# A change to a kernel

A Trainium2 kernel in Tile. Each change is traced through the code before it is run; then its result is given, and at the end why.

## The inputs

From the reference program:

~~~python
D_MODEL = 2048
BATCH = 1
SEQ = 256
DEPTH = 2
DEC_BATCH = 1
DEC_SEQ = 32
PAST_LEN = 256
CHUNK = 64
Q_BLOCK = 128
N_MIXERS = 2
N_RG = (DEPTH + 1) // 2
N_ATTN = DEPTH // 2
D_RNN = D_MODEL
RG_BLOCKS = 16
RG_BLK = D_RNN // RG_BLOCKS
RG_CONV_W = 4
RG_C = 8.0
N_HEADS = 8
HEAD_DIM = D_MODEL // (2 * N_HEADS)
D_ATT = 2 * N_HEADS * HEAD_DIM
D_FF = 5632
FFN_CONV_W = 3
EPS = 1e-6
NEG_INF = -1e30
kernel_name = "hybrid_rglru_diffattn_convffn_stream_step"
_drawn_inputs = setup_inputs
def setup_inputs(seed: int = 0) -> dict:
    key = jax.random.key(seed)
    ks = jax.random.split(key, 32)
    f32 = jnp.float32
    nrm = lambda k, shape, s: jax.random.normal(k, shape, f32) * s
    u_lam = jax.random.uniform(ks[13], (N_RG, D_RNN), f32, minval=0.9, maxval=0.999)
    return {
        "x_prompt": nrm(ks[0], (BATCH, SEQ, D_MODEL), 1.0),
        "x_sample": nrm(ks[1], (DEC_BATCH, DEC_SEQ, D_MODEL), 1.0),
        "state_rglru_conv": nrm(ks[2], (N_RG, DEC_BATCH, RG_CONV_W - 1, D_RNN), 1.0),
        "state_rglru_h": nrm(ks[3], (N_RG, DEC_BATCH, D_RNN), 0.5),
        "cache_attn_k": nrm(ks[4], (N_ATTN, DEC_BATCH, PAST_LEN, 2 * N_HEADS, HEAD_DIM), 1.0),
        "cache_attn_v": nrm(ks[5], (N_ATTN, DEC_BATCH, PAST_LEN, N_HEADS, 2 * HEAD_DIM), 1.0),
        "state_ffn_conv": nrm(ks[6], (DEPTH, DEC_BATCH, FFN_CONV_W - 1, 2 * D_FF), 1.0),
        "rg_norm": 1.0 + nrm(ks[7], (N_RG, D_MODEL), 0.02),
        "rg_w_in": nrm(ks[8], (N_RG, D_MODEL, 2 * D_RNN), D_MODEL ** -0.5),
        "rg_conv_w": nrm(ks[9], (N_RG, RG_CONV_W, D_RNN), RG_CONV_W ** -0.5),
        "rg_conv_b": nrm(ks[10], (N_RG, D_RNN), 0.01),
        "rg_gate_w": nrm(ks[11], (N_RG, RG_BLOCKS, RG_BLK, 2 * RG_BLK), RG_BLK ** -0.5),
        "rg_gate_b": nrm(ks[12], (N_RG, RG_BLOCKS, 2 * RG_BLK), 0.01),
        "rg_log_lambda": jnp.log(u_lam) - jnp.log1p(-u_lam),
        "rg_w_out": nrm(ks[14], (N_RG, D_RNN, D_MODEL), D_RNN ** -0.5),
        "at_norm": 1.0 + nrm(ks[15], (N_ATTN, D_MODEL), 0.02),
        "at_w_qkv": nrm(ks[16], (N_ATTN, D_MODEL, 3 * D_ATT), D_MODEL ** -0.5),
        "at_lambda": nrm(ks[17], (N_ATTN, 4, HEAD_DIM), 0.1),
        "at_subln": 1.0 + nrm(ks[18], (N_ATTN, 2 * HEAD_DIM), 0.02),
        "at_w_out": nrm(ks[19], (N_ATTN, D_ATT, D_MODEL), D_ATT ** -0.5),
        "ffn_norm": 1.0 + nrm(ks[20], (DEPTH, D_MODEL), 0.02),
        "ffn_w_up": nrm(ks[21], (DEPTH, D_MODEL, 2 * D_FF), D_MODEL ** -0.5),
        "ffn_conv_w": nrm(ks[22], (DEPTH, FFN_CONV_W, 2 * D_FF), FFN_CONV_W ** -0.5),
        "ffn_conv_b": nrm(ks[23], (DEPTH, 2 * D_FF), 0.01),
        "ffn_w_down": nrm(ks[24], (DEPTH, D_FF, D_MODEL), D_FF ** -0.5),
        "final_norm": 1.0 + nrm(ks[25], (D_MODEL,), 0.02),
    }
def setup_inputs(seed=0):
    import zlib
    import numpy as np
    out = dict(_drawn_inputs(seed))
    spreads = {}
    factors = {'rg_gate_b': 8.0,
     'at_norm': 2.732,
     'at_subln': 5.736,
     'ffn_conv_b': 4.666,
     'final_norm': 2.722}
    for name, (base, spread) in spreads.items():
        noise = np.random.default_rng([zlib.crc32(name.encode()), seed]).standard_normal(out[name].shape)
        drawn = base * np.exp(spread * noise) if base else spread * noise
        out[name] = __import__('jax').numpy.asarray(drawn.astype(out[name].dtype))
    for name, factor in factors.items():
        out[name] = (out[name] * factor).astype(out[name].dtype)
    return out
~~~

## The kernel

This version passes the check below.

~~~python
import math
from contextlib import ExitStack
import numpy as np
import concourse.bacc as bacc
import concourse.bass as bass
import concourse.tile as tile
from concourse import bass_utils, mybir
from concourse.masks import make_identity
F32 = mybir.dt.float32
F32R = mybir.dt.float32r
I32 = mybir.dt.int32
AF = mybir.ActivationFunctionType
OP = mybir.AluOpType
AX = mybir.AxisListType
P = 128
D = 2048
NS, NP = 32, 256
T = NS + NP
KC = D // P
DFF = 5632
NF = DFF // P
HALF = NF // 2
NH = 8
EPS = 1e-6
NEG = -1e30
LAM0 = 0.8 - 0.6 * math.exp(-0.3 * 1)
SCALE = 128.0 ** -0.5
REC_W = 296
REC_N = 292
REC_P = 36
UP_W = 292
UP_N = 290
UP_P = 34
RG_COLS = {}
FF_COLS = {}
def _cols(table, parts):
    off = 0
    for name, n in parts:
        table[name] = (off, n)
        off += n
    return off
N_RG = _cols(RG_COLS, [("norm", KC), ("cw", 4 * KC), ("cb", KC), ("gb", 2 * KC), ("ll", KC),
                       ("h0", KC), ("hist", 3 * KC), ("an", KC), ("sub", 2), ("fin", KC)])
N_FF = _cols(FF_COLS, [("n0", KC), ("n1", KC)]
             + [(f"{k}{l}", n * 2 * NF) for l in range(2) for k, n in (("w", 3), ("b", 1), ("h", 2))])
class Stream:
    def __init__(self):
        self.units = []
        self.pending = []
        self.done = set()
        self.seq = 0
    def at(self, due, fn):
        self.pending.append((due, self.seq, fn))
        self.seq += 1
    def chain(self, base, *stages):
        if stages:
            lag, fn = stages[0]
            def run():
                fn()
                self.chain(base, *stages[1:])
            self.at(base + lag, run)
    def run_due(self, now):
        while True:
            ready = [e for e in self.pending if e[0] <= now]
            if not ready:
                return
            e = min(ready, key=lambda a: (a[0], a[1]))
            self.pending.remove(e)
            e[2]()
    def force(self, keys):
        while any(k not in self.done for k in keys):
            e = min(self.pending, key=lambda a: (a[0], a[1]))
            self.pending.remove(e)
            e[2]()
def trunk(ctx, tc, d, prefetch=5, ahead=3):
    nc = tc.nc
    S = Stream()
    const = ctx.enter_context(tc.tile_pool(name="const", bufs=1))
    main = ctx.enter_context(tc.tile_pool(name="main", bufs=1))
    wpool = ctx.enter_context(tc.tile_pool(name="wpool", bufs=4))
    com = ctx.enter_context(tc.tile_pool(name="com", bufs=2))
    pacc = ctx.enter_context(tc.tile_pool(name="pacc", bufs=4, space=bass.MemoryType.PSUM))
    psS = ctx.enter_context(tc.tile_pool(name="psS", bufs=1, space=bass.MemoryType.PSUM))
    psA = ctx.enter_context(tc.tile_pool(name="psA", bufs=2, space=bass.MemoryType.PSUM))
    x = [main.tile([P, T], F32, tag=f"x{c}", name=f"x{c}") for c in range(KC)]
    xh = [main.tile([P, T], F32R, tag=f"xh{c}", name=f"xh{c}") for c in range(KC)]
    xl = [main.tile([P, T], F32R, tag=f"xl{c}", name=f"xl{c}") for c in range(KC)]
    Hh = [main.tile([P, T], F32R, tag=f"Hh{c}", name=f"Hh{c}") for c in range(KC)]
    Hl = [main.tile([P, T], F32R, tag=f"Hl{c}", name=f"Hl{c}") for c in range(KC)]
    crg = const.tile([P, N_RG], F32, tag="crg", name="crg")
    cff = const.tile([P, N_FF], F32, tag="cff", name="cff")
    ones = const.tile([P, P], F32, tag="ones", name="ones")
    ident = const.tile([P, P], F32, tag="ident", name="ident")
    lam = const.tile([P, 4], F32, tag="lam", name="lam")
    spc = const.tile([P, 6, KC], F32, tag="spc", name="spc")
    subc = const.tile([P, 2], F32, tag="subc", name="subc")
    st_conv = const.tile([P, KC, 2, 3], F32, tag="st_conv", name="st_conv")
    st_h = const.tile([P, KC, 2], F32, tag="st_h", name="st_h")
    st_ff = const.tile([P, 2 * NF, 2, 2], F32, tag="st_ff", name="st_ff")
    def rg(name, i, n=1):
        o = RG_COLS[name][0] + i
        return crg[:, o:o + n]
    def ff(name, i, n=1):
        o = FF_COLS[name][0] + i
        return cff[:, o:o + n]
    def r32(t):
        return t.bitcast(F32)
    def split(hi, lo, src):
        nc.scalar.activation(hi, src, AF.Copy)
        nc.vector.tensor_sub(lo, src, r32(hi))
    def norm_hi(c, gcol):
        nc.scalar.activation(xh[c], x[c], AF.Copy, scale=gcol)
    def norm_lo(c, gcol, key):
        nc.vector.scalar_tensor_tensor(xl[c], x[c], gcol, r32(xh[c]), op0=OP.mult, op1=OP.subtract)
        S.done.add((key, c))
    acc_box = {}
    def norm_sq(c):
        sq = com.tile([P, T], F32, tag="sq", name="sq", bufs=3)
        nc.scalar.activation(sq, x[c], AF.Square)
        if c == 0:
            acc_box["a"] = com.tile([P, T], F32, tag="ssq", name="ssq", bufs=1)
            nc.gpsimd.tensor_copy(acc_box["a"], sq)
        elif c == KC - 1:
            acc_box["b"] = sq
        else:
            nc.gpsimd.tensor_add(acc_box["a"], acc_box["a"], sq)
    def rsqrt_steps(total, n, tag, bufs):
        v = com.tile([P, T], F32, tag="nv", name="nv", bufs=1)
        z = com.tile([P, T], F32, tag="nz", name="nz", bufs=1)
        y = com.tile([P, T], F32, tag=tag, name=tag, bufs=bufs)
        def guess():
            nc.vector.tensor_scalar(v, total, 1.0 / n, EPS, op0=OP.mult, op1=OP.add)
            nc.vector.tensor_scalar(y.bitcast(I32), v.bitcast(I32), -0.5, float(0x5F3759DF),
                                    op0=OP.mult, op1=OP.add)
        def cubic():
            nc.vector.tensor_mul(z, y, y)
            nc.vector.tensor_mul(z, z, v)
            nc.vector.scalar_tensor_tensor(z, z, -10.0 / 3.0, z, op0=OP.add, op1=OP.mult)
            nc.vector.scalar_tensor_tensor(y, z, 5.0, y, op0=OP.add, op1=OP.mult)
        def newton():
            nc.vector.tensor_mul(z, y, y)
            nc.vector.scalar_tensor_tensor(z, z, -0.5 * (3.0 / 8.0) ** 3, v, op0=OP.mult, op1=OP.mult)
            nc.vector.scalar_tensor_tensor(y, z, 1.5 * 3.0 / 8.0, y, op0=OP.add, op1=OP.mult)
        return y, guess, cubic, newton
    def rsqrt_row(total, n, tag, bufs):
        y, *steps = rsqrt_steps(total, n, tag, bufs)
        for f in steps:
            f()
        return y
    rb_box = {}
    def norm_row(key):
        ps = psA.tile([P, 512], F32, tag="A", name="ssq_ps")
        nc.tensor.matmul(ps[:, :T], ones, acc_box["a"], start=True, stop=False)
        nc.tensor.matmul(ps[:, :T], ones, acc_box["b"], start=False, stop=True)
        rb_box["r"] = rsqrt_row(ps[:, :T], D, "rb", 1)
        S.done.add((key, "r"))
    def evac_scaled(dst, ps, key):
        S.force([(key, "r")])
        nc.vector.tensor_mul(dst, ps, rb_box["r"][:, :ps.shape[-1]])
    def tile_units(src, m, k0, cuts, hi, lo, need, done, bank=None):
        st = {"ps": None, "bank": bank}
        out = []
        n = sum(cuts)
        a = 0
        for w in cuts:
            ks = list(range(a, a + w))
            out.append(dict(src=src[m, :, (k0 + a) * P:(k0 + a + w) * P], ks=ks, hi=hi, lo=lo, st=st,
                            first=a == 0, last=a + w == n, need=[need(k) for k in ks], done=done,
                            pre=None))
            a += w
        return out
    def phase(tiles, group):
        out = []
        head, rest = tiles[:group], tiles[group:]
        for i in range(max(len(t) for t in head)):
            for t in head:
                if i < len(t):
                    out.append(t[i])
        for t in rest:
            out += t
        S.units += out
        return out
    def residual_done(m, gcol, key, final):
        def done(i, ps):
            def s1():
                nc.vector.tensor_add(x[m], x[m], ps[:, :T])
                if final is None:
                    return
                if final:
                    norm_sq(m)
                    nc.scalar.activation(x[m], x[m], AF.Copy, scale=gcol)
                    S.done.add((key, m))
                    return
                norm_hi(m, gcol)
                norm_sq(m)
                S.at(i + 2, lambda: norm_lo(m, gcol, key))
            S.at(i + 1, s1)
            if final is not None and m == KC - 1:
                S.at(i + 3, lambda: norm_row(key))
        return done
    rgp_cm = tc.tile_pool(name="rgp", bufs=2)
    rgp = rgp_cm.__enter__()
    pools = {"rg": (rgp_cm, rgp)}
    recbuf = [rgp.tile([P, REC_W], F32, tag=f"rec{i}", name=f"rec{i}", bufs=1) for i in range(2)]
    lamb = rgp.tile([P, 4, P], F32, tag="lamb", name="lamb", bufs=1)
    rgs = {}
    gws = {}
    def gate_weights_load(n):
        raw = rgp.tile([P, 256], F32, tag="gwr", name="gwr")
        nc.sync.dma_start(raw, d["w_gate"][n])
        gws[n] = raw
    def gate_weights_split(n):
        hi = rgp.tile([P, 256], F32R, tag="gwh", name="gwh")
        lo = rgp.tile([P, 256], F32R, tag="gwl", name="gwl")
        split(hi, lo, gws[n])
        gws[n] = (hi, lo)
    def rec_done(n):
        def done(i, ps):
            buf = recbuf[n % 2]
            e = rgs[n] = {}
            k = n % 2
            def s1():
                gate_weights_load(n)
                nc.gpsimd.tensor_copy(buf[:, 0:3], rg("hist", 3 * n, 3))
                S.force([("n0", "r")])
                rb = rb_box["r"]
                nc.vector.tensor_mul(buf[:, 3:35], ps[:, 0:NS], rb[:, 0:NS])
                nc.vector.tensor_mul(buf[:, 39:295], ps[:, NS:T], rb[:, NS:T])
                e["xc"] = rgp.tile([P, REC_N], F32, tag="xc", name="xc", bufs=4)
                nc.scalar.activation(e["xc"], buf[:, 0:REC_N], AF.Identity,
                                     scale=rg("cw", n), bias=rg("cb", n))
                nc.gpsimd.tensor_copy(st_conv[:, n, 0, :], buf[:, 292:295])
                nc.gpsimd.tensor_copy(st_conv[:, n, 1, :], buf[:, 32:35])
            def s2():
                for t in range(1, 4):
                    nc.vector.scalar_tensor_tensor(e["xc"], buf[:, t:t + REC_N], rg("cw", t * KC + n),
                                                   e["xc"], op0=OP.mult, op1=OP.add)
            def s3():
                e["h"] = rgp.tile([P, REC_N], F32R, tag="xch", name="xch")
                nc.scalar.activation(e["h"], e["xc"], AF.Copy)
                gate_weights_split(n)
            def s4():
                e["l"] = rgp.tile([P, REC_N], F32R, tag="xcl", name="xcl")
                nc.vector.tensor_sub(e["l"], e["xc"], r32(e["h"]))
            def s6():
                gp = psS.tile([P, 2, 512], F32, tag="S", name="gate_ps")
                e["gp"] = gp
                wh, wl = gws[n]
                for j in range(2):
                    c0 = j * P
                    o = gp[:, j, :REC_N]
                    nc.tensor.matmul(o, wh[:, c0:c0 + P], e["h"], start=True, stop=False)
                    nc.tensor.matmul(o, wh[:, c0:c0 + P], e["l"], start=False, stop=False)
                    nc.tensor.matmul(o, wl[:, c0:c0 + P], e["h"], start=False, stop=True)
            def s7():
                gp = e["gp"]
                r = rgp.tile([P, REC_N], F32, tag="r", name="r", bufs=2)
                e["i"] = rgp.tile([P, REC_N], F32, tag="ip", name="ip", bufs=4)
                nc.scalar.activation(r, gp[:, 0, :REC_N], AF.Sigmoid, bias=rg("gb", 2 * n))
                nc.scalar.activation(e["i"], gp[:, 1, :REC_N], AF.Sigmoid, bias=rg("gb", 2 * n + 1))
                e["t"] = rgp.tile([P, REC_N], F32, tag="t", name="t", bufs=4)
                nc.scalar.activation(e["t"], r, AF.Tanh, scale=spc[:, 0, n:n + 1])
                e["q"] = rgp.tile([P, REC_N], F32, tag="q", name="q", bufs=2)
                nc.scalar.activation(e["q"], e["t"], AF.Copy, bias=1.0)
                nc.gpsimd.tensor_mul(e["i"], e["i"], e["xc"])
            def s8():
                nc.vector.reciprocal(e["q"], e["q"])
                nc.gpsimd.tensor_mul(e["i"], e["i"], e["q"])
            def s9():
                e["a"] = rgp.tile([P, REC_N], F32, tag="a", name="a", bufs=4)
                nc.scalar.activation(e["a"], e["q"], AF.Copy, scale=2.0, bias=-1.0)
            stages = [(1, s1), (2, s2), (3, s3), (4, s4), (6, s6), (7, s7), (8, s8), (9, s9)]
            if k == 1:
                def s10():
                    for q in (n - 1, n):
                        u = rgs[q]
                        nc.scalar.activation(u["t"], u["t"], AF.Sqrt, scale=4.0)
                        nc.gpsimd.tensor_mul(u["i"], u["i"], u["t"])
                def s11(q):
                    def f():
                        u = rgs[q]
                        u["hs"] = rgp.tile([P, T], F32, tag="hs", name="hs", bufs=4)
                        nc.vector.tensor_tensor_scan(u["hs"][:, 0:NS], u["a"][:, 0:NS], u["i"][:, 0:NS],
                                                     rg("h0", q), op0=OP.mult, op1=OP.add)
                        nc.vector.tensor_tensor_scan(u["hs"][:, NS:T], u["a"][:, REC_P:REC_N],
                                                     u["i"][:, REC_P:REC_N], 0.0,
                                                     op0=OP.mult, op1=OP.add)
                        nc.gpsimd.tensor_copy(st_h[:, q, :], u["hs"][:, NS - 1:T:NP])
                        S.done.add(("hs", q))
                    return f
                stages += [(10, s10), (11, s11(n - 1)), (12, s11(n))]
            S.chain(i, *stages)
        return done
    def gate_done(n):
        def done(i, ps):
            e = {}
            k = n % 2
            def s1():
                e["y"] = rgp.tile([P, T], F32, tag="y", name="y", bufs=4)
                evac_scaled(e["y"], ps[:, :T], "n0")
            def s2():
                nc.scalar.activation(e["y"], e["y"], AF.Gelu_apprx_tanh)
            def s3():
                S.force([("hs", n)])
                nc.gpsimd.tensor_mul(e["y"], e["y"], rgs[n]["hs"])
            def s4():
                nc.scalar.activation(Hh[n], e["y"], AF.Copy)
            def s5():
                nc.vector.tensor_sub(Hl[n], e["y"], r32(Hh[n]))
                S.done.add(("H0", n))
            w = 0 if k else 2
            S.chain(i, (1, s1), (2 + w, s2), (3 + w, s3), (4 + w, s4), (5 + w, s5))
        return done
    ffx = {}
    def up_done(l, half, j, branch, pair):
        def done(i, ps):
            f = branch * NF + half * HALF + j
            key = f"n{2 * l + 1}"
            def s1():
                buf = pair.setdefault(("buf", branch), ffx["buf"][ffx["n"] % 3])
                ffx["n"] += 1
                nc.gpsimd.tensor_copy(buf[:, 0:2], ff(f"h{l}", 2 * f, 2))
                S.force([(key, "r")])
                rb = rb_box["r"]
                nc.vector.tensor_mul(buf[:, 2:34], ps[:, 0:NS], rb[:, 0:NS])
                nc.vector.tensor_mul(buf[:, 36:292], ps[:, NS:T], rb[:, NS:T])
                c = pair[branch] = ffx["pool"].tile([P, UP_N], F32, tag=f"c{branch}", name="c")
                nc.scalar.activation(c, buf[:, 0:UP_N], AF.Identity,
                                     scale=ff(f"w{l}", f), bias=ff(f"b{l}", f))
                nc.gpsimd.tensor_copy(st_ff[:, f, 0, :], buf[:, 290:292])
                nc.gpsimd.tensor_copy(st_ff[:, f, 1, :], buf[:, 32:34])
            def s2():
                c, buf = pair[branch], pair[("buf", branch)]
                for t in range(1, 3):
                    nc.vector.scalar_tensor_tensor(c, buf[:, t:t + UP_N], ff(f"w{l}", t * 2 * NF + f), c,
                                                   op0=OP.mult, op1=OP.add)
            def s3():
                nc.scalar.activation(pair[0], pair[0], AF.Gelu_apprx_tanh)
            def s3b():
                h = pair["h"] = ffx["pool"].tile([P, T], F32, tag="h", name="h")
                g, u = pair[0], pair[1]
                nc.vector.tensor_mul(h[:, 0:NS], g[:, 0:NS], u[:, 0:NS])
                nc.vector.tensor_mul(h[:, NS:T], g[:, UP_P:UP_N], u[:, UP_P:UP_N])
                nc.scalar.activation(ffx["h"][j], h, AF.Copy)
            def s4():
                nc.vector.tensor_sub(ffx["l"][j], pair["h"], r32(ffx["h"][j]))
                S.done.add((("up", l, half), j))
            if branch == 0:
                S.chain(i, (1, s1), (2, s2), (3, s3))
            else:
                S.chain(i, (1, s1), (2, s2), (3, s3b), (4, s4))
        return done
    at = {}
    def head_cache_load(h):
        p = at["pool"]
        kr = p.tile([P, 2, NP], F32, tag="kr", name="kr", bufs=1)
        vr = p.tile([P, 2, NP], F32, tag="vr", name="vr", bufs=1)
        nc.sync.dma_start(kr, d["cache_k"][h])
        nc.sync.dma_start(vr, d["cache_v"][h])
        at[("cr", h)] = (kr, vr)
    def head_cache_split(h, nm):
        p = at["pool"]
        w = T if nm == "k" else NP
        hi = p.tile([P, 2, w], F32R, tag=f"c{nm}h", name="ch", bufs=1)
        lo = p.tile([P, 2, w], F32R, tag=f"c{nm}l", name="cl", bufs=1)
        split(hi[:, :, 0:NP], lo[:, :, 0:NP], at[("cr", h)][nm == "v"])
        at[("c" + nm, h)] = (hi, lo)
    def qk_done(h, which, j):
        def done(i, ps):
            e = {}
            def s1():
                if which == "q" and j == 0:
                    head_cache_load(h)
                p = at["pool"]
                e["f"] = p.tile([P, T], F32, tag="qkf", name="qkf", bufs=3)
                evac_scaled(e["f"], ps[:, :T], "n2")
                e["h"] = p.tile([P, T], F32R, tag=f"{which}h{j}", name="qkh", bufs=1)
                nc.scalar.activation(e["h"], e["f"], AF.Copy)
            def s2():
                p = at["pool"]
                e["l"] = p.tile([P, T], F32R, tag=f"{which}l{j}", name="qkl", bufs=1)
                nc.vector.tensor_sub(e["l"], e["f"], r32(e["h"]))
                at[(which, h, j)] = (e["h"], e["l"])
                if which == "k":
                    ckh, ckl = at[("ck", h)]
                    nc.scalar.activation(ckh[:, j, NP:T], e["f"][:, 0:NS], AF.Copy)
                    nc.vector.tensor_sub(ckl[:, j, NP:T], e["f"][:, 0:NS], r32(ckh)[:, j, NP:T])
                if which == "q" and j == 1:
                    head_cache_split(h, "k")
            S.chain(i, (1, s1), (2, s2))
            if which == "k":
                S.at(i + 3, lambda: nc.sync.dma_start(d["o_k"][2 * h + j], e["f"]))
                if j == 1:
                    lags = (5, 6, 8, 11, 12) if h < NH - 1 else (4, 5, 6, 8, 9)
                    S.chain(i, *[(t, lambda f=f: f(h)) for t, f in
                                 zip(lags, (scores, softmax, combine, probs_t, probs_lo))])
                    S.at(i + 3, lambda: head_cache_split(h, "v"))
        return done
    def mm3(o, a, b, start=True, stop=True):
        (ah, al), (bh, bl) = a, b
        nc.tensor.matmul(o, ah, bh, start=start, stop=False)
        nc.tensor.matmul(o, ah, bl, start=False, stop=False)
        nc.tensor.matmul(o, al, bh, start=False, stop=stop)
    def cut(pair, *sl):
        return tuple(t[sl] for t in pair)
    def scores(h):
        al = slice(None)
        sp = psS.tile([P, 2, 512], F32, tag="S", name="sc_ps")
        at[("sp", h)] = sp
        at[("ss", h)] = []
        for j in range(2):
            q, k = at[("q", h, j)], at[("k", h, j)]
            mm3(sp[:, j, 0:128], cut(q, al, slice(32, 160)), cut(k, al, slice(32, 160)))
            mm3(sp[:, j, 128:384], cut(q, al, slice(160, 288)), cut(k, al, slice(32, 288)))
            ss = psA.tile([P, 512], F32, tag="A", name="ss_ps")
            ck = cut(at[("ck", h)], al, j)
            mm3(ss[:, 0:T], cut(q, al, slice(0, 128)), ck)
            at[("ss", h)].append(ss)
        nc.vector.memset(sp[0:64, :, 64:128], NEG)
        nc.vector.memset(sp[0:64, :, 320:384], NEG)
    def softmax(h):
        p = at["pool"]
        sp, ss = at[("sp", h)], at[("ss", h)]
        mx = p.tile([P, 6], F32, tag="mx", name="mx")
        sm = p.tile([P, 6], F32, tag="sm", name="sm")
        mxs = p.tile([P, 2], F32, tag="mxs", name="mxs")
        sms = p.tile([P, 2], F32, tag="sms", name="sms")
        nc.vector.tensor_reduce(mx[:, 0:2], sp[:, :, 0:128], axis=AX.X, op=OP.max)
        nc.vector.tensor_reduce(mx[:, 2:4], sp[:, :, 128:384], axis=AX.X, op=OP.max)
        nc.vector.tensor_scalar(mx[:, 0:4], mx[:, 0:4], -SCALE, None, op0=OP.mult)
        for j in range(2):
            nc.vector.tensor_reduce(mxs[0:NS, j:j + 1], ss[j][0:NS, 0:T], axis=AX.X, op=OP.max)
        nc.vector.tensor_scalar(mxs[0:NS], mxs[0:NS], -SCALE, None, op0=OP.mult)
        pp = p.tile([P, 2, 384], F32, tag="pp", name="pp", bufs=1)
        pps = p.tile([P, 2, T], F32, tag="pps", name="pps", bufs=1)
        for b, (lo, hi) in enumerate(((0, 128), (128, 384))):
            for j in range(2):
                c = 2 * b + j
                nc.scalar.activation(pp[:, j, lo:hi], sp[:, j, lo:hi], AF.Exp, scale=SCALE,
                                     bias=mx[:, c:c + 1], accum_out=sm[:, c:c + 1])
        for j in range(2):
            nc.scalar.activation(pps[0:NS, j, :], ss[j][0:NS, 0:T], AF.Exp, scale=SCALE,
                                 bias=mxs[0:NS, j:j + 1], accum_out=sms[0:NS, j:j + 1])
        at[("p", h)] = (pp, pps, sm, sms)
    def combine(h):
        pp, pps, sm, sms = at[("p", h)]
        nc.vector.reciprocal(sm[:, 0:4], sm[:, 0:4])
        nc.vector.reciprocal(sms[0:NS], sms[0:NS])
        for c in (1, 3):
            nc.vector.tensor_scalar(sm[:, c:c + 1], sm[:, c:c + 1], lam[:, 3:4], None, op0=OP.mult)
        nc.vector.tensor_scalar(sms[0:NS, 1:2], sms[0:NS, 1:2], lam[0:NS, 3:4], None, op0=OP.mult)
        for b, (lo, hi) in enumerate(((0, 128), (128, 384))):
            nc.vector.tensor_scalar(pp[:, 0, lo:hi], pp[:, 0, lo:hi], sm[:, 2 * b:2 * b + 1], None,
                                    op0=OP.mult)
            nc.vector.scalar_tensor_tensor(pp[:, 0, lo:hi], pp[:, 1, lo:hi], sm[:, 2 * b + 1:2 * b + 2],
                                           pp[:, 0, lo:hi], op0=OP.mult, op1=OP.add)
        nc.vector.tensor_scalar(pps[0:NS, 0, :], pps[0:NS, 0, :], sms[0:NS, 0:1], None, op0=OP.mult)
        nc.vector.scalar_tensor_tensor(pps[0:NS, 0, :], pps[0:NS, 1, :], sms[0:NS, 1:2],
                                       pps[0:NS, 0, :], op0=OP.mult, op1=OP.add)
    def probs_t(h):
        p = at["pool"]
        pp, pps = at[("p", h)][:2]
        tp = psA.tile([P, 512], F32, tag="A", name="pt_ps")
        for b in range(2):
            nc.tensor.transpose(tp[:, 32 * b:32 * b + 32], pps[0:NS, 0, 128 * b:128 * b + 128],
                                ident[0:NS, 0:NS])
        for b in range(3):
            nc.tensor.transpose(tp[:, 64 + 128 * b:192 + 128 * b], pp[:, 0, 128 * b:128 * b + 128], ident)
        nc.tensor.transpose(tp[0:NS, 448:480], pps[0:NS, 0, 256:288], ident[0:NS, 0:NS])
        hi = p.tile([P, 480], F32R, tag="pth", name="pth", bufs=1)
        lo = p.tile([P, 480], F32R, tag="ptl", name="ptl", bufs=1)
        nc.scalar.activation(hi[:, 0:448], tp[:, 0:448], AF.Copy)
        nc.scalar.activation(hi[0:NS, 448:480], tp[0:NS, 448:480], AF.Copy)
        at[("pt", h)] = (hi, lo, tp)
    def probs_lo(h):
        hi, lo, tp = at[("pt", h)]
        nc.vector.tensor_sub(lo[:, 0:448], tp[:, 0:448], r32(hi)[:, 0:448])
        nc.vector.tensor_sub(lo[0:NS, 448:480], tp[0:NS, 448:480], r32(hi)[0:NS, 448:480])
        S.done.add(("pt", h))
    def v_done(h, e_):
        def done(i, ps):
            def s1():
                f = at["pool"].tile([P, T], F32, tag="vf", name="vf")
                evac_scaled(f, ps[:, :T], "n2")
                at[("vf", h, e_)] = f
            def s2():
                p = at["pool"]
                tp = psS.tile([P, 2, 512], F32, tag="S", name="vt_ps")
                for z in range(2):
                    f = at[("vf", h, z)]
                    nc.tensor.transpose(tp[:, 0, 128 * z:128 * z + 128], f[:, 32:160], ident)
                    nc.tensor.transpose(tp[:, 0, 256 + 128 * z:384 + 128 * z], f[:, 160:288], ident)
                    nc.tensor.transpose(tp[0:NS, 1, 128 * z:128 * z + 128], f[:, 0:32], ident)
                vh, vl = (p.tile([P, 512], F32R, tag="vp" + z, name="vp", bufs=1) for z in "hl")
                sh, sl = (p.tile([P, 256], F32R, tag="vs" + z, name="vs", bufs=1) for z in "hl")
                nc.scalar.activation(vh, tp[:, 0, :], AF.Copy)
                nc.scalar.activation(sh[0:NS], tp[0:NS, 1, 0:256], AF.Copy)
                nc.vector.tensor_sub(vl, tp[:, 0, :], r32(vh))
                nc.vector.tensor_sub(sl[0:NS], tp[0:NS, 1, 0:256], r32(sh)[0:NS])
                at[("v", h)] = (vh, vl)
                at[("vs", h)] = (sh, sl)
            S.at(i + 1, s1)
            S.at(i + 3, lambda: nc.sync.dma_start(d["o_v"][2 * h + e_], at[("vf", h, e_)]))
            if e_ == 1:
                lags = (4, 9, 11) if h < NH - 1 else (2, 6, 7)
                S.chain(i, (lags[0], s2), (lags[1], lambda: av(h)), (lags[2], lambda: subln(h, i + lags[2])))
        return done
    def av(h):
        S.force([("pt", h)])
        p = at["pool"]
        pt = at[("pt", h)][:2]
        cv = at[("cv", h)]
        al = slice(None)
        at[("o", h)] = []
        sqs = []
        for e_ in range(2):
            c = slice(128 * e_, 128 * e_ + 128)
            o = psA.tile([P, 512], F32, tag="A", name="o_ps")
            v0 = cut(at[("v", h)], al, slice(128 * e_, 128 * e_ + 128))
            v1 = cut(at[("v", h)], al, slice(256 + 128 * e_, 384 + 128 * e_))
            vs = cut(at[("vs", h)], slice(0, NS), c)
            mm3(o[:, 0:32], cut(cv, al, 0, c), cut(pt, al, slice(0, 32)), stop=False)
            mm3(o[:, 0:32], cut(cv, al, 1, c), cut(pt, al, slice(32, 64)), start=False, stop=False)
            mm3(o[:, 0:32], vs, cut(pt, slice(0, NS), slice(448, 480)), start=False)
            mm3(o[:, 32:288], v0, cut(pt, al, slice(64, 320)), stop=False)
            mm3(o[:, 160:288], v1, cut(pt, al, slice(320, 448)), start=False)
            sq = p.tile([P, T], F32, tag="osq", name="osq")
            nc.scalar.activation(sq, o[:, :T], AF.Square)
            os_ = p.tile([P, T], F32, tag="os", name="os")
            nc.scalar.activation(os_, o[:, :T], AF.Copy, scale=subc[:, e_:e_ + 1])
            at[("o", h)].append(os_)
            sqs.append(sq)
        nc.gpsimd.tensor_add(sqs[0], sqs[0], sqs[1])
        at[("osq", h)] = sqs[0]
    def subln(h, now):
        ps = psA.tile([P, 512], F32, tag="A", name="osq_ps")
        nc.tensor.matmul(ps[:, :T], ones, at[("osq", h)], start=True, stop=True)
        r, *steps = rsqrt_steps(ps[:, :T], 256, "ro", 1)
        def out():
            for e_ in range(2):
                nc.vector.tensor_mul(at[("o", h)][e_], at[("o", h)][e_], r)
                nc.scalar.activation(Hh[2 * h + e_], at[("o", h)][e_], AF.Copy)
        def out_lo():
            for e_ in range(2):
                c = 2 * h + e_
                nc.vector.tensor_sub(Hl[c], at[("o", h)][e_], r32(Hh[c]))
                S.done.add(("H1", c))
        steps += [out, out_lo]
        steps[0]()
        lags = (1, 2, 4, 5) if h < NH - 1 else (0, 0, 0, 0)
        S.chain(now, *zip(lags, steps[1:]))
    def need_of(key):
        return lambda k: (key, k)
    order = [("r", 0), ("r", 1), ("g", 0), ("g", 1), ("r", 2), ("r", 3)]
    for n in range(4, KC, 2):
        order += [("r", n), ("r", n + 1), ("g", n - 2), ("g", n - 1)]
    order += [("g", KC - 2), ("g", KC - 1)]
    tiles = [tile_units(d["w_in"], n + (KC if w == "r" else 0), 0, [8, 8] if (w, n) != ("r", 0) else [2, 2, 4, 8], xh, xl, need_of("n0"),
                        rec_done(n) if w == "r" else gate_done(n)) for w, n in order]
    S.units += tiles[0][:2]
    tiles[0] = tiles[0][2:]
    phase(tiles, 4)
    def open_pool(name, old):
        def f():
            if old:
                cm = pools.pop(old)[0]
                cm.__exit__(None, None, None)
            cm = tc.tile_pool(name=name, bufs=2)
            pools[name] = (cm, cm.__enter__())
        return f
    phase([tile_units(d["w_rg_out"], m, 0, [8, 8], Hh, Hl, need_of("H0"),
                           residual_done(m, ff("n0", m), "n1", False)) for m in range(KC)], 4)
    def ffn(l, nkey_next, gnext, final, old):
        name = f"ffn{l}"
        def begin():
            open_pool(name, old)()
            p = pools[name][1]
            ffx["pool"] = p
            ffx["n"] = 0
            ffx["h"] = Hh + [p.tile([P, T], F32R, tag=f"Hh{c}", name="Hhx", bufs=1) for c in range(KC, HALF)]
            ffx["l"] = Hl + [p.tile([P, T], F32R, tag=f"Hl{c}", name="Hlx", bufs=1) for c in range(KC, HALF)]
            ffx["buf"] = [p.tile([P, UP_W], F32, tag=f"up{c}", name=f"up{c}", bufs=1) for c in range(3)]
            for b in ffx["buf"]:
                nc.gpsimd.memset(b[:, 34:36], 0.0)
        for half in range(2):
            tiles = []
            for j in range(HALF):
                pair = {}
                for br in range(2):
                    m = br * NF + half * HALF + j
                    tiles.append(tile_units(d[f"w_up{l}"], m, 0, [8, 8], xh, xl, need_of(f"n{2 * l + 1}"),
                                            up_done(l, half, j, br, pair)))
            us = phase(tiles, 4 if half == 0 else 1)
            if half == 0:
                us[0]["pre"] = begin
            hi, lo = LazyList(ffx, "h"), LazyList(ffx, "l")
            phase([tile_units(d[f"w_dn{l}"], m, half * HALF, [8, 7, 7], hi, lo, need_of(("up", l, half)),
                              residual_done(m, gnext(m), nkey_next, None if half == 0 else final))
                   for m in range(KC)], 4)
    class LazyList:
        def __init__(self, box, key):
            self.box, self.key = box, key
        def __getitem__(self, i):
            return self.box[self.key][i]
    ffn(0, "n2", lambda m: rg("an", m), False, "rg")
    def attn_begin():
        nc.scalar.dma_start(d["o_ffn0"], st_ff.rearrange("p f s r -> p (f s r)"))
        open_pool("attn", "ffn0")()
        at["pool"] = pools["attn"][1]
    tiles = []
    for h in range(NH):
        for w, base in (("q", 0), ("k", KC)):
            for j in range(2):
                tiles.append(tile_units(d["w_qkv"], base + 2 * h + j, 0, [8, 8], xh, xl, need_of("n2"),
                                        qk_done(h, w, j)))
        for e_ in range(2):
            tiles.append(tile_units(d["w_qkv"], 2 * KC + 2 * h + e_, 0, [8, 8], xh, xl, need_of("n2"),
                                    v_done(h, e_)))
    ua = phase(tiles, 4)
    ua[0]["pre"] = attn_begin
    phase([tile_units(d["w_at_out"], m, 0, [8, 6, 2] if m < 6 else [8, 8], Hh, Hl, need_of("H1"),
                      residual_done(m, ff("n1", m), "n3", False), m - 4 if m in (4, 5) else None)
           for m in range(KC)], 6)
    ffn(1, "n4", lambda m: rg("fin", m), True, "attn")
    S.at(len(S.units) - 3 * KC + 8,
         lambda: nc.sync.dma_start(d["o_ffn1"], st_ff.rearrange("p f s r -> p (f s r)")))
    units = S.units
    def load(u):
        u["raw"] = wpool.tile([P, 1024], F32, tag="wr", name="wr", bufs=4)
        n = len(u["ks"]) * P
        nc.sync.dma_start(u["raw"][:, :n], u["src"])
    def cut_hi(u):
        n = len(u["ks"]) * P
        u["wh"] = wpool.tile([P, 1024], F32R, tag="wh", name="wh")
        nc.scalar.activation(u["wh"][:, :n], u["raw"][:, :n], AF.Copy)
    def cut_lo(u):
        n = len(u["ks"]) * P
        u["wl"] = wpool.tile([P, 1024], F32R, tag="wl", name="wl")
        nc.vector.tensor_sub(u["wl"][:, :n], u["raw"][:, :n], r32(u["wh"])[:, :n])
    def cutw(u):
        cut_hi(u)
        cut_lo(u)
    nc.vector.memset(ones, 1.0)
    for b in recbuf:
        nc.gpsimd.memset(b, 0.0)
    def load_x(a, b):
        for c in range(a, b):
            nc.sync.dma_start(x[c], d["x"][c])
    def split_x(a, b):
        for c in range(a, b):
            norm_hi(c, rg("norm", c))
            norm_lo(c, rg("norm", c), "n0")
    def square_x(a, b):
        for c in range(a, b):
            norm_sq(c)
    nc.sync.dma_start(crg, d["p_rg"])
    for i, (a, b) in enumerate(((0, 2), (2, 4), (4, 8))):
        load(units[i])
        load_x(a, b)
    load(units[3])
    load_x(8, 12)
    load(units[4])
    load_x(12, KC)
    make_identity(nc, ident)
    for i, (a, b) in enumerate(((0, 2), (2, 4), (4, 8))):
        cutw(units[i])
        split_x(a, b)
    cutw(units[3])
    def side_loads():
        nc.sync.dma_start(cff, d["p_ff"])
        nc.sync.dma_start(lamb, d["p_lam"].partition_broadcast(P))
    def coef():
        l = rg("ll", 0, KC)
        o, e, s, s2, q, _ = (spc[:, i, :] for i in range(6))
        nc.scalar.activation(e, l, AF.Abs)
        nc.scalar.activation(e, e, AF.Exp, scale=-1.0)
        nc.vector.tensor_scalar(s, e, 2.0, None, op0=OP.add)
        nc.vector.reciprocal(s, s)
        nc.vector.tensor_mul(s, s, e)
        nc.vector.tensor_mul(s2, s, s)
        nc.vector.memset(q, 1.0 / 17)
        for k in range(7, -1, -1):
            nc.vector.tensor_mul(q, q, s2)
            nc.vector.tensor_scalar(q, q, 1.0 / (2 * k + 1), None, op0=OP.add)
        nc.vector.tensor_mul(q, q, s)
        nc.vector.tensor_scalar(o, l, -1.0, 0.0, op0=OP.mult, op1=OP.max)
        nc.vector.scalar_tensor_tensor(o, q, 2.0, o, op0=OP.mult, op1=OP.add)
        nc.vector.tensor_scalar(o, o, 4.0, None, op0=OP.mult)
    def lam_setup():
        pr = lamb[:, 0:4:2, :]
        nc.vector.tensor_mul(pr, lamb[:, 0:4:2, :], lamb[:, 1:4:2, :])
        nc.vector.tensor_reduce(lam[:, 0:2], pr, axis=AX.X, op=OP.add)
        nc.scalar.activation(lam[:, 0:2], lam[:, 0:2], AF.Exp)
        nc.vector.tensor_sub(lam[:, 2:3], lam[:, 1:2], lam[:, 0:1])
        nc.vector.tensor_scalar(lam[:, 3:4], lam[:, 2:3], -LAM0, None, op0=OP.add)
        nc.vector.tensor_scalar(subc, rg("sub", 0, 2), 1.0 - LAM0, None, op0=OP.mult)
    S.at(1, lambda: split_x(8, 12))
    S.at(2, lambda: split_x(12, KC))
    S.at(2, lambda: square_x(0, 8))
    S.at(3, lambda: square_x(8, KC))
    S.at(7, lambda: norm_row("n0"))
    S.at(9, coef)
    S.at(12, side_loads)
    S.at(40, lam_setup)
    rg_end = 64 + 14
    def rg_states():
        nc.scalar.dma_start(d["o_conv"], st_conv.rearrange("p c s r -> p (c s r)"))
        nc.scalar.dma_start(d["o_h"], st_h.rearrange("p c s -> p (c s)"))
    S.at(rg_end, rg_states)
    spare = {}
    dma_ptr, cut_ptr = 5, 4
    for i, u in enumerate(units):
        while dma_ptr < len(units) and dma_ptr <= i + prefetch:
            load(units[dma_ptr])
            dma_ptr += 1
        cuts = units[cut_ptr:i + ahead + 1]
        cut_ptr += len(cuts)
        for c in cuts:
            cut_hi(c)
        S.run_due(i)
        for c in cuts:
            cut_lo(c)
        if u["pre"]:
            u["pre"]()
        S.force(u["need"])
        if u["first"]:
            bank = u["st"]["bank"]
            if bank is None:
                u["st"]["ps"] = pacc.tile([P, 512], F32, tag="acc", name="acc")
            else:
                if bank == 0:
                    spare["ps"] = psS.tile([P, 2, 512], F32, tag="S", name="spare")
                u["st"]["ps"] = spare["ps"][:, bank, :]
        ps = u["st"]["ps"]
        nk = len(u["ks"])
        for z, k in enumerate(u["ks"]):
            o = ps[:, :T]
            wh, wl = u["wh"][:, z * P:(z + 1) * P], u["wl"][:, z * P:(z + 1) * P]
            h, lo = u["hi"][k], u["lo"][k]
            nc.tensor.matmul(o, wh, h, start=u["first"] and z == 0, stop=False)
            nc.tensor.matmul(o, wh, lo, start=False, stop=False)
            nc.tensor.matmul(o, wl, h, start=False, stop=u["last"] and z == nk - 1)
        if u["last"]:
            u["done"](i, ps)
    S.run_due(10 ** 9)
    rb = rb_box["r"]
    for c in range(KC):
        eng = nc.gpsimd if c % 3 == 2 else nc.vector
        eng.tensor_mul(x[c], x[c], rb)
        nc.sync.dma_start(d["y"][c], x[c])
    for cm, _ in list(pools.values())[::-1]:
        cm.__exit__(None, None, None)
def build(arrays, outs):
    nc = bacc.Bacc("TRN2", target_bir_lowering=False, num_devices=1)
    d = {}
    for k, a in arrays.items():
        d[k] = nc.dram_tensor(k, a.shape, mybir.dt.from_np(a.dtype), kind="ExternalInput").ap()
    for k, s in outs.items():
        d[k] = nc.dram_tensor(k, s, F32, kind="ExternalOutput").ap()
    with tile.TileContext(nc) as tc, ExitStack() as ctx:
        with tc.manual_schedule():
            trunk(ctx, tc, d)
    nc.finalize()
    return nc
def vec(a):
    a = a.reshape(-1, a.shape[-1] // P, P)
    return a.transpose(2, 0, 1).reshape(P, -1)
def rows(a):
    a = a.reshape(a.shape[0], -1, P)
    return a.transpose(2, 1, 0).reshape(P, -1)
def weight(a):
    k, m = a.shape
    return np.ascontiguousarray(
        a.reshape(k // P, P, m // P, P).transpose(2, 1, 0, 3)).reshape(m // P, P, k)
def kernel(x_prompt, x_sample, state_rglru_conv, state_rglru_h, cache_attn_k, cache_attn_v,
           state_ffn_conv, rg_norm, rg_w_in, rg_conv_w, rg_conv_b, rg_gate_w, rg_gate_b,
           rg_log_lambda, rg_w_out, at_norm, at_w_qkv, at_lambda, at_subln, at_w_out,
           ffn_norm, ffn_w_up, ffn_conv_w, ffn_conv_b, ffn_w_down, final_norm):
    g = {k: np.asarray(v) for k, v in locals().items()}
    a = {}
    xt = np.concatenate([g["x_sample"][0], g["x_prompt"][0]], axis=0)
    a["x"] = np.ascontiguousarray(xt.T).reshape(KC, P, T)
    a["p_rg"] = np.ascontiguousarray(np.concatenate([
        vec(g["rg_norm"]), vec(g["rg_conv_w"][0]), vec(g["rg_conv_b"]),
        rows(g["rg_gate_b"][0].reshape(KC, 2, P).transpose(1, 0, 2).reshape(2, D)),
        vec(g["rg_log_lambda"]), vec(g["state_rglru_h"][0]), rows(g["state_rglru_conv"][0, 0]),
        vec(g["at_norm"]), vec(g["at_subln"]), vec(g["final_norm"][None])], axis=1))
    parts = [vec(g["ffn_norm"][0:1]), vec(g["ffn_norm"][1:2])]
    for l in range(2):
        parts += [vec(g["ffn_conv_w"][l]), vec(g["ffn_conv_b"][l:l + 1]), rows(g["state_ffn_conv"][l, 0])]
    a["p_ff"] = np.ascontiguousarray(np.concatenate(parts, axis=1))
    a["p_lam"] = np.ascontiguousarray(g["at_lambda"][0])
    a["w_gate"] = np.ascontiguousarray(g["rg_gate_w"][0])
    a["w_in"] = weight(g["rg_w_in"][0])
    a["w_rg_out"] = weight(g["rg_w_out"][0])
    a["w_qkv"] = weight(g["at_w_qkv"][0])
    a["w_at_out"] = weight(g["at_w_out"][0])
    for l in range(2):
        a[f"w_up{l}"] = weight(g["ffn_w_up"][l])
        a[f"w_dn{l}"] = weight(g["ffn_w_down"][l])
    a["cache_k"] = np.ascontiguousarray(
        g["cache_attn_k"][0, 0].reshape(NP, NH, 2, P).transpose(1, 3, 2, 0))
    a["cache_v"] = np.ascontiguousarray(
        g["cache_attn_v"][0, 0].reshape(2, P, NH, 256).transpose(2, 1, 0, 3))
    outs = {"y": (KC, P, T), "o_conv": (P, KC * 6), "o_h": (P, KC * 2), "o_k": (2 * NH, P, T),
            "o_v": (2 * NH, P, T), "o_ffn0": (P, 8 * NF), "o_ffn1": (P, 8 * NF)}
    nc = build(a, outs)
    res = bass_utils.run_bass_kernel_spmd(nc, [a], core_ids=[0]).results[0]
    r = {k: np.asarray(res[k]) for k in outs}
    y = r["y"].reshape(D, T).T
    conv = r["o_conv"].reshape(P, KC, 2, 3).transpose(2, 3, 1, 0).reshape(2, 1, 1, 3, D)
    hst = r["o_h"].reshape(P, KC, 2).transpose(2, 1, 0).reshape(2, 1, 1, D)
    k = r["o_k"].reshape(D, T).T
    v = r["o_v"].reshape(D, T).T
    fc = np.stack([r[f"o_ffn{l}"].reshape(P, 2 * NF, 2, 2).transpose(2, 3, 1, 0).reshape(2, 2, 2 * DFF)
                   for l in range(2)])
    c = np.ascontiguousarray
    return (c(y[NS:][None]), c(y[:NS][None]),
            c(conv[0]), c(hst[1]), c(k[NS:].reshape(1, 1, NP, 2 * NH, P)),
            c(v[NS:].reshape(1, 1, NP, NH, 256)), c(fc[:, 0][:, None]),
            c(conv[1]), c(hst[0]), c(k[:NS].reshape(1, 1, NS, 2 * NH, P)),
            c(v[:NS].reshape(1, 1, NS, NH, 256)), c(fc[:, 1][:, None]))
~~~

## The check

Each version is built for the chip and then run in the instruction-level simulator with its race detector on. The run must end, and the outputs must be finite and agree with the reference within bounds. A version can fail by a data race, a semaphore race, a deadlock, NaN or inf, wrong values, a read of memory that it has not written, or a refusal by the build. The simulator fills memory that was never written with NaN and refuses most reads of bytes that still belong to an earlier tile. Tile gives a tile its slot at its first write; tiles of one tag take their slots in the order in which the code first writes them, while other ready work may be reordered; a deadlock over slots is found when the kernel is built. The race detector takes semaphore waits and drains, with what follows from them, as order. Queue order serves between TensorE's matmuls and transposes, except in the row-tile case below; on another engine it does not order a compute instruction's write after an earlier compute instruction's read, whatever the distance. It also counts as data races, when nothing orders them, two engines on one PSUM bank and 32-partition quadrant, reads included; two matmuls from different row tiles of one tiling mode into one bank and quadrant; and two Pool instructions in which different Q7 cores both read or both write the same 16 partitions, the cores being counted from each operand's start partition. A wait on an engine's compute instruction covers its earlier compute instructions. Most reads of SBUF or PSUM bytes last written under another tensor's name are refused, padding included.

## Change 1, to the kernel above

~~~diff
--- before.py
+++ after.py
@@ -114,12 +114,18 @@
         nc.vector.scalar_tensor_tensor(xl[c], x[c], gcol, r32(xh[c]), op0=OP.mult, op1=OP.subtract)
         S.done.add((key, c))
     acc_box = {}
-    def norm_sq(c):
+    def norm_sq(c, odd=False):
         sq = com.tile([P, T], F32, tag="sq", name="sq", bufs=3)
         nc.scalar.activation(sq, x[c], AF.Square)
         if c == 0:
             acc_box["a"] = com.tile([P, T], F32, tag="ssq", name="ssq", bufs=1)
             nc.gpsimd.tensor_copy(acc_box["a"], sq)
+        elif odd:
+            if c == 1:
+                acc_box["b"] = rgp.tile([P, T], F32, tag="t", name="ssq1", bufs=4)
+                nc.vector.tensor_copy(acc_box["b"], sq)
+            else:
+                nc.vector.tensor_add(acc_box["b"], acc_box["b"], sq)
         elif c == KC - 1:
             acc_box["b"] = sq
         else:
@@ -269,7 +275,9 @@
             def s9():
                 e["a"] = rgp.tile([P, REC_N], F32, tag="a", name="a", bufs=4)
                 nc.scalar.activation(e["a"], e["q"], AF.Copy, scale=2.0, bias=-1.0)
-            stages = [(1, s1), (2, s2), (3, s3), (4, s4), (6, s6), (7, s7), (8, s8), (9, s9)]
+            w = 2 if n < 2 else 0
+            stages = [(1, s1), (2, s2), (3, s3), (4, s4)]
+            stages += [(t + w, f) for t, f in ((6, s6), (7, s7), (8, s8), (9, s9))]
             if k == 1:
                 def s10():
                     for q in (n - 1, n):
@@ -288,7 +296,7 @@
                         nc.gpsimd.tensor_copy(st_h[:, q, :], u["hs"][:, NS - 1:T:NP])
                         S.done.add(("hs", q))
                     return f
-                stages += [(10, s10), (11, s11(n - 1)), (12, s11(n))]
+                stages += [(10 + w, s10), (11 + w, s11(n - 1)), (12 + w, s11(n))]
             S.chain(i, *stages)
         return done
     def gate_done(n):
@@ -301,7 +309,6 @@
             def s2():
                 nc.scalar.activation(e["y"], e["y"], AF.Gelu_apprx_tanh)
             def s3():
-                S.force([("hs", n)])
                 nc.gpsimd.tensor_mul(e["y"], e["y"], rgs[n]["hs"])
             def s4():
                 nc.scalar.activation(Hh[n], e["y"], AF.Copy)
@@ -309,7 +316,17 @@
                 nc.vector.tensor_sub(Hl[n], e["y"], r32(Hh[n]))
                 S.done.add(("H0", n))
             w = 0 if k else 2
-            S.chain(i, (1, s1), (2 + w, s2), (3 + w, s3), (4 + w, s4), (5 + w, s5))
+            S.at(i + 1, s1)
+            S.at(i + 2 + w, s2)
+            due = [i + 3 + w]
+            def poll():
+                if ("hs", n) in S.done:
+                    s3()
+                    S.chain(due[0], (1, s4), (2, s5))
+                else:
+                    due[0] += 1
+                    S.at(due[0], poll)
+            S.at(due[0], poll)
         return done
     ffx = {}
     def up_done(l, half, j, branch, pair):
@@ -618,7 +635,7 @@
                                     v_done(h, e_)))
     ua = phase(tiles, 4)
     ua[0]["pre"] = attn_begin
-    phase([tile_units(d["w_at_out"], m, 0, [8, 6, 2] if m < 6 else [8, 8], Hh, Hl, need_of("H1"),
+    phase([tile_units(d["w_at_out"], m, 0, [8, 4, 4] if m < 6 else [8, 8], Hh, Hl, need_of("H1"),
                       residual_done(m, ff("n1", m), "n3", False), m - 4 if m in (4, 5) else None)
            for m in range(KC)], 6)
     ffn(1, "n4", lambda m: rg("fin", m), True, "attn")
@@ -652,15 +669,14 @@
             norm_lo(c, rg("norm", c), "n0")
     def square_x(a, b):
         for c in range(a, b):
-            norm_sq(c)
+            norm_sq(c, odd=c % 2 == 1)
     nc.sync.dma_start(crg, d["p_rg"])
     for i, (a, b) in enumerate(((0, 2), (2, 4), (4, 8))):
         load(units[i])
         load_x(a, b)
     load(units[3])
-    load_x(8, 12)
     load(units[4])
-    load_x(12, KC)
+    load_x(8, KC)
     make_identity(nc, ident)
     for i, (a, b) in enumerate(((0, 2), (2, 4), (4, 8))):
         cutw(units[i])
@@ -674,18 +690,18 @@
         o, e, s, s2, q, _ = (spc[:, i, :] for i in range(6))
         nc.scalar.activation(e, l, AF.Abs)
         nc.scalar.activation(e, e, AF.Exp, scale=-1.0)
-        nc.vector.tensor_scalar(s, e, 2.0, None, op0=OP.add)
+        nc.gpsimd.tensor_scalar(s, e, 2.0, None, op0=OP.add)
         nc.vector.reciprocal(s, s)
-        nc.vector.tensor_mul(s, s, e)
-        nc.vector.tensor_mul(s2, s, s)
-        nc.vector.memset(q, 1.0 / 17)
+        nc.gpsimd.tensor_mul(s, s, e)
+        nc.gpsimd.tensor_mul(s2, s, s)
+        nc.gpsimd.memset(q, 1.0 / 17)
         for k in range(7, -1, -1):
-            nc.vector.tensor_mul(q, q, s2)
-            nc.vector.tensor_scalar(q, q, 1.0 / (2 * k + 1), None, op0=OP.add)
-        nc.vector.tensor_mul(q, q, s)
-        nc.vector.tensor_scalar(o, l, -1.0, 0.0, op0=OP.mult, op1=OP.max)
-        nc.vector.scalar_tensor_tensor(o, q, 2.0, o, op0=OP.mult, op1=OP.add)
-        nc.vector.tensor_scalar(o, o, 4.0, None, op0=OP.mult)
+            nc.gpsimd.tensor_mul(q, q, s2)
+            nc.gpsimd.tensor_scalar(q, q, 1.0 / (2 * k + 1), None, op0=OP.add)
+        nc.gpsimd.tensor_mul(q, q, s)
+        nc.gpsimd.tensor_scalar(q, q, 8.0, None, op0=OP.mult)
+        nc.gpsimd.tensor_scalar(o, l, -4.0, 0.0, op0=OP.mult, op1=OP.max)
+        nc.gpsimd.tensor_add(o, o, q)
     def lam_setup():
         pr = lamb[:, 0:4:2, :]
         nc.vector.tensor_mul(pr, lamb[:, 0:4:2, :], lamb[:, 1:4:2, :])
@@ -696,8 +712,8 @@
         nc.vector.tensor_scalar(subc, rg("sub", 0, 2), 1.0 - LAM0, None, op0=OP.mult)
     S.at(1, lambda: split_x(8, 12))
     S.at(2, lambda: split_x(12, KC))
-    S.at(2, lambda: square_x(0, 8))
-    S.at(3, lambda: square_x(8, KC))
+    for i in range(4):
+        S.at(3 + i, lambda a=4 * i: square_x(a, a + 4))
     S.at(7, lambda: norm_row("n0"))
     S.at(9, coef)
     S.at(12, side_loads)
~~~

### Trace

1. Hunks in order.
   - `norm_sq(c, odd)`: odd chunks accumulate on Vector in a new [128,288] tile, `ssq1`, tag `t` of `rgp`.
   - `rec_done`: stages s6 to s11 move 2 units later for n < 2.
   - `gate_done`: `S.force([("hs", n)])` goes; `poll` replaces it, with s4 and s5 chained after.
   - `w_at_out`: cuts [8,6,2] become [8,4,4] for m < 6.
   - `square_x` passes `odd`; x[8..11] loads after `load(units[4])`.
   - `coef`: most operations move to gpsimd and the constants are refolded.
   - The squares are due 3, 4, 5 and 6 instead of 2 and 3.

2. Unit numbering. tiles[0] has 4 units, of which 0 and 1 go first. Then r0=2, r1=3, g0=4, g1=5, r0 last=6, r1 last=7, g0 last=8, g1 last=9. Then r2=10,11; r3=12,13; r4=14,15; r5=16,17; g2=18,19; g3=20,21; r6=22,23. The last recurrent tile r15 ends at 57 and g15 at 65.

3. Does `acc_box["b"]` exist before it is read? c=1 runs at due 3 and does `tensor_copy(acc_box["b"], sq)` over all 288 columns. The adds c=3..15 run at dues 3 to 6, c=15 taking the `odd` branch before `elif c == KC - 1`. `norm_row` is due 7. `rgp` is a closure name bound well before the first call. a holds c=0,2,..,14 and b the odd ones, so the two matmuls with `ones` sum all 16. Later norms call `norm_sq(m)` with odd False, so c=15 rebinds b to `sq` as before. The sum is complete.

4. Tag `t`, 4 slots. First writes: ssq1 at 3, t0 at 6+9=15, t1 at 16, t2 at 11+7=18, t3 at 20, t4 at 22. t3 takes ssq1's slot, whose last reader is the matmul at 7. t4 takes t0's; s10 of r1 runs at 7+12=19 and is t0's last use apart from the product issued there. t5 at 24 follows the same s10. Size 288 against 292 columns: a tag's slot is sized to the largest, and `activation(e["t"], r, ...)` writes all 292 before any read. No stale bytes.

5. Tag `sq`, 3 slots: Square c on Scalar waits for a free slot, which a reader on Pool or Vector frees. Could Vector be stuck behind something that needs a later Square? At i=3 Vector has `cut_lo(5)` before and the copies in `run_due`, none of which depends on later Squares.

6. Weight tiles against the later squares. `cut_hi(9)` at i=6 comes before the squares due 6 on Scalar, and `norm_row`'s matmuls precede unit 7's on TensorE. With 2 slots, wh9 would wait for unit 7 and close a cycle. `wpool` has bufs=4, so wh9 waits for unit 5, ahead of `norm_row`. At i=7 `cut_hi(10)` waits for unit 6, also ahead. Acyclic.

7. Delayed stages without the force. r0: s6 at 14, s7 15, s8 16, s9 17; r1: 15, 16, 17, 18, s10 19, scans at 20 and 21.
   - `psS` has one slot. At due 15, s6(1) (queued at 11) comes before s7(0) (queued at 14), so gp1's matmul is issued before the Scalar reads of gp0. That matmul waits for those reads. They need only gp0, `crg` and free tiles, and nothing on Scalar between the two needs gp1. No cycle. s6(2)=17 follows s7(1)=16; s6(3)=19 follows s7(2)=18.
   - `xch`/`gwh`, 2 slots: s3(2) at 14 wants slot 0; s6(0), due 14, was queued at 10 and runs first. s3(3)=16 follows s6(1)=15. `xcl` at 15 follows 14.
   - `xc`, 4 slots: xc4 at 16, last use of xc0 at 15. xc5 at 18, xc1 at 16.
   - `ip`: i4 at 22, scan of i0 at 20; i5 at 24, scan of i1 at 21. `a`: a4 at 24. `q`, 2 slots: q2 at 18, s9(0) at 17; q3 at 20, s9(1) at 18.
   - `gwr`: raw 2 is loaded at 12, raw 0 read at 9.

8. `poll`. g1 first polls at 12, g0 at 13, and both advance one unit at a time until hs0 (20) and hs1 (21). y0 and y1 stay live to about 24; y2 at 20 and y3 at 22 take the other two slots and y4 comes at 28. `hs4` at 17+11=28 reuses hs0's slot, read by 21. A middle trip: g4 ends at 27, polls at 32, hs4 was done at 28. Last: g15 polls at 68, hs15 is done at 69. s3 runs only with `("hs", n)` in `S.done`, so `rgs[n]["hs"]` exists.

9. Can `S.force` spin on polls? Unit 70 needs ("H0", 8..15). Force always pops the smallest due; the scan stage due 69 has by then already run in `run_due`, as has the poll that finds it, so s4 and s5 are reached. Terminates. `rg_states` is due 78, after the last `st_h` copy at 69, so it reads nothing unwritten.

10. PSUM accumulators, 4 slots: r2 at unit 10 needs s1(0) at 7; r3 at 12 needs s1(1) at 8; r4 at 14 needs g0's s1 at 9; r5 at 16 needs g1's at 10. Satisfied.

11. x loads: the Sync queue waits at `load(units[4])` for the `wr` slot of unit 0, freed by `cutw(units[0])`, which needs only its own weights. x[8..11] are needed at due 1 and do not feed that cut.

12. `coef` algebra: before, 4*(max(-l,0)+2*q*s); now max(-4l,0)+8*q*s, the same. All operands are fp32 SBUF slices starting at partition 0, so legal as operands for GpSimd, which cannot touch PSUM and does not here. Every core stays on its own 16 partitions. The reciprocal stays on Vector between Pool operations; Tile tracks that dependency. First reader of `spc[:, 0]` is s7 at 15, after due 9.

13. `w_at_out`: 8+4+4=16 blocks, still 3 units per tile, so the unit count is unchanged. Let L be the last V unit. The third cuts begin at L+13 and need k 12..15, the second at L+7 need k 8..11 (heads 4 and 5, finished). The spare `S` tile is first written at L+5, after the V transposes at L+2. `start`/`stop` follow `first`/`last`, one group per bank.

14. Weighing: no step left a fault. The riskiest new access is `ssq1` sharing tag `t`; `norm_row` at 7, before t3 at 20, closes it. Next is the loss of the force, closed by the `S.done` test in `poll` and the slot times of step 7. The version is expected to pass.

Verdict before the run: it passes the check (chance of passing: 87 in 100).

### Result

The version passed the check.

## Why change 1 passed

A near version deadlocked:

~~~text
DeadlockException: Deadlock detected!
Tile wr_1090 (needed by I-1091, InstDMACopy from kernel.py::648) is waiting for a slot of tag 'wr' (without tag= or offset=, a tile's tag is its name) of pool 'wpool' (bufs=4); all of that tag's slots are held by wr_1044, wr_870, wr_932, wr_985.
Tile q_995 (needed by I-996, InstActivation from kernel.py::270) is waiting for a slot of tag 'q' (without tag= or offset=, a tile's tag is its name) of pool 'rgp' (bufs=2); all of that tag's slots are held by q_887, q_949.
If the tiles on a line above must be live at the same time, raise bufs= for their tag or give some of them another tag.
  line 823, in kernel: nc = build(a, outs)
[cut]
~~~

From that version to this one:

~~~diff
--- before.py
+++ after.py
@@ -276,5 +276,5 @@
                 e["a"] = rgp.tile([P, REC_N], F32, tag="a", name="a", bufs=4)
                 nc.scalar.activation(e["a"], e["q"], AF.Copy, scale=2.0, bias=-1.0)
-            w = 3 if n < 2 else 0
+            w = 2 if n < 2 else 0
             stages = [(1, s1), (2, s2), (3, s3), (4, s4)]
             stages += [(t + w, f) for t, f in ((6, s6), (7, s7), (8, s8), (9, s9))]
~~~

The thinnest place is tag `q`, `bufs=2`. `s7` gives q2 its slot with `nc.scalar.activation(e["q"], e["t"], AF.Copy, bias=1.0)`. That slot is q0's, whose last reader is `s9(0)`, also on Scalar. The code therefore must write `s9(0)` before `s7(2)`.

r0 ends at unit 6 and r2 at unit 11. With `w = 2`, `s9(0)` is due 6+11=17 and `s7(2)` is due 11+7=18, so q0 is released one unit early. For the next pair, `s9(1)` is due 18 and `s7(3)` due 20.

The near version's `w = 3` puts `s9(0)` at 18 as well. `run_due` breaks the tie by `seq`. At 17, `s6(2)`, queued at 15, runs before `s8(0)`, queued at 16, so `s7(2)` is queued ahead of `s9(0)`. The Scalar write of q2 then waits for a slot whose reader stands behind it on Scalar. The message shows this: `q_995` waits while both slots of `q` are held by `q_887` and `q_949`, likely q0 and q1. `wr_1090` waits as well, likely because the cuts that free `wr` sit behind the blocked Scalar write.

The deciding rule is the stated one, a tile gets its slot at its first write, in code order within its tag, together with `tc.manual_schedule()`, under which Scalar issues its instructions in the order written. The message confirms the waits.

The trace in hindsight. The forecast was right. Step 7 decided it with "q2 at 18, s9(0) at 17", the single-unit margin that the near version loses. It closed `q` with times only and did not call it the tightest margin; step 14 named the `ssq1` sharing of tag `t` as riskiest instead, where the gap is 7 against 20. The pass settles for the build and simulator the doubts about `poll` ending under `S.force`, the Scalar and TensorE order over `psS`, and the Sync queue at `load(units[4])`. Behaviour on a chip was not run.

To carry over. When a change delays the stages of some tiles but not of later ones sharing a small tag, compare the last reader's due time with the next first write's in that tag. Where they tie on one in-order engine, work out the `seq` order too.
